# A change to a kernel

A Trainium2 kernel in raw Bass. Each change is traced through the code before it is run; then its result is given, and at the end why.

## The inputs

From the reference program:

~~~python
D_MODEL = 2048
BATCH = 1
SEQ = 256
DEPTH = 2
N_MIXERS = 2
N_HEADS = 16
HEAD_DIM = D_MODEL // N_HEADS
D_FF = 4 * D_MODEL
CONV_WIDTH = 3
Q_BLOCK = 128
N_ATTN_LAYERS = (DEPTH + 1) // 2
N_CONV_LAYERS = DEPTH // 2
N_MOD = 6
DEEPNORM_ALPHA = (2.0 * DEPTH) ** 0.25
DEEPNORM_BETA = (8.0 * DEPTH) ** -0.25
LN_EPS = 1e-5
MOD_INIT_SCALE = 0.1
kernel_name = "hybrid_stickbreak_shortconv_deepnorm_adaln"
_drawn_inputs = setup_inputs
def setup_inputs(seed: int = 0) -> dict:
    key = jax.random.key(seed)
    ks = jax.random.split(key, 20)
    d, f = D_MODEL, D_FF
    nrm = jax.random.normal
    x = nrm(ks[0], (BATCH, SEQ, d), jnp.float32)
    c = nrm(ks[1], (BATCH, d), jnp.float32)
    mod_w = nrm(ks[2], (DEPTH, d, N_MOD * d), jnp.float32) * (d ** -0.5) * MOD_INIT_SCALE
    mod_b = nrm(ks[3], (DEPTH, N_MOD * d), jnp.float32) * 0.01
    ln_g = 1.0 + 0.02 * nrm(ks[4], (DEPTH, 2, d), jnp.float32)
    ln_b = 0.02 * nrm(ks[5], (DEPTH, 2, d), jnp.float32)
    v_col_scale = jnp.concatenate([jnp.ones((2 * d,), jnp.float32),
                                   jnp.full((d,), DEEPNORM_BETA, jnp.float32)])
    attn_w_qkv = nrm(ks[6], (N_ATTN_LAYERS, d, 3 * d), jnp.float32) * (d ** -0.5) * v_col_scale
    attn_w_o = nrm(ks[7], (N_ATTN_LAYERS, d, d), jnp.float32) * (d ** -0.5) * DEEPNORM_BETA
    conv_w_in = nrm(ks[8], (N_CONV_LAYERS, d, 3 * d), jnp.float32) * (d ** -0.5)
    conv_w = nrm(ks[9], (N_CONV_LAYERS, CONV_WIDTH, d), jnp.float32) * (CONV_WIDTH ** -0.5)
    conv_b = nrm(ks[10], (N_CONV_LAYERS, d), jnp.float32) * 0.01
    conv_w_out = nrm(ks[11], (N_CONV_LAYERS, d, d), jnp.float32) * (d ** -0.5) * DEEPNORM_BETA
    mlp_w1 = nrm(ks[12], (DEPTH, d, f), jnp.float32) * (d ** -0.5) * DEEPNORM_BETA
    mlp_b1 = nrm(ks[13], (DEPTH, f), jnp.float32) * 0.01
    mlp_w2 = nrm(ks[14], (DEPTH, f, d), jnp.float32) * (f ** -0.5) * DEEPNORM_BETA
    mlp_b2 = nrm(ks[15], (DEPTH, d), jnp.float32) * 0.01
    return {"x": x, "c": c, "mod_w": mod_w, "mod_b": mod_b, "ln_g": ln_g, "ln_b": ln_b,
            "attn_w_qkv": attn_w_qkv, "attn_w_o": attn_w_o,
            "conv_w_in": conv_w_in, "conv_w": conv_w, "conv_b": conv_b, "conv_w_out": conv_w_out,
            "mlp_w1": mlp_w1, "mlp_b1": mlp_b1, "mlp_w2": mlp_w2, "mlp_b2": mlp_b2}
def setup_inputs(seed=0):
    import zlib
    import numpy as np
    out = dict(_drawn_inputs(seed))
    spreads = {}
    factors = {'mod_b': 5.646, 'conv_b': 8.0, 'mlp_b1': 8.0, 'mlp_b2': 5.372}
    for name, (base, spread) in spreads.items():
        noise = np.random.default_rng([zlib.crc32(name.encode()), seed]).standard_normal(out[name].shape)
        drawn = base * np.exp(spread * noise) if base else spread * noise
        out[name] = __import__('jax').numpy.asarray(drawn.astype(out[name].dtype))
    for name, factor in factors.items():
        out[name] = (out[name] * factor).astype(out[name].dtype)
    return out
~~~

## The kernel

This version passes the check below. Parts that the changes do not touch are left out, as marked.

~~~python
from contextlib import ExitStack
import numpy as np
import concourse.bass as bass
from concourse import mybir
F32 = mybir.dt.float32
F32R = mybir.dt.float32r
ALU = mybir.AluOpType
ACT = mybir.ActivationFunctionType
P = 128
CREDIT_RAW = 8
CREDIT_SPLIT = 4
CREDIT_BANKS = 2
CREDIT_STAGE = 2
SHIFT_M, SCALE_M, GATE_M, SHIFT_F, SCALE_F, GATE_F = range(6)
UNITS = 6
def build_trunk(nc, x, c, mod_w, mod_b, ln_g, ln_b, attn_w_qkv, attn_w_o,
                conv_w_in, conv_w, conv_b, conv_w_out, mlp_w1, mlp_b1, mlp_w2, mlp_b2, out):
    _, T, D = x.shape
    DEPTH = mod_w.shape[0]
    FF = mlp_w1.shape[2]
    KT = D // P
    TT = T // P
    HEADS = KT
    GC = 512
    GT = GC // P
    NCH = 8
    CK = KT // NCH
    NG = D // GC
    FC = FF // D
# ... lines 30 to 37 left out
    W_O = 3 * NG
    W_MLP = [W_O + NG, 0]
    W_CIN = W_MLP[0] + 2 * NG * FC
    W_COUT = W_CIN + 3 * NG
    W_MLP[1] = W_COUT + NG
    W_END = W_MLP[1] + 2 * NG * FC
    W_TAIL = [W_O, W_CIN - NG, W_COUT, W_END - NG]
# ... lines 45 to 49 left out
    UNIT_GROUPS = ([W_MLP[0] + f * 2 * NG + g for f in range(FC) for g in range(NG)]
                   + [W_CIN + i for i in range(3 * NG)]
                   + [W_MLP[1] + f * 2 * NG + g for f in range(FC) for g in range(NG)])
    QUADS = P // 32
    SWAP_DMAS = 16 * QUADS
    QUARTERS = KT // GT
# ... lines 56 to 61 left out
    CHUNKS = [(v, jj) for v, (_, _, jjs) in enumerate(VISITS) for jj in jjs]
    LAST_CHUNK = {v: n for n, (v, _) in enumerate(CHUNKS)}
    N_VISITS = len(VISITS)
    QC = QKV * PART_CH
    BANK0 = N_VISITS - W_O
    def goes_on(v):
        return LEADING <= v < 2 * LEADING or QKV + LEADING <= v < N_VISITS
    MODT = UNITS * KT
    RING = 5
    WIDE = 2 * GC
    WT = WIDE // P
    HALVES = D // WIDE
    UNIT_ORDER = [GATE_M, SHIFT_F, SCALE_F, GATE_F, UNITS + SHIFT_M, UNITS + SCALE_M, UNITS + SHIFT_F,
                  UNITS + SCALE_F, UNITS + GATE_M, UNITS + GATE_F]
    GATES = [GATE_M, GATE_F, UNITS + GATE_M, UNITS + GATE_F]
    STARTS = QUARTERS + 1
    N_BLOCKS = STARTS + HALVES * len(UNIT_ORDER)
    PAIRS = KT // 2
    START_TILES = 2 * PAIRS
    PART_OPS = 2 * PAIRS + 1
    def start_tiles(b):
        return slice(b * GT // 2, (b + 1) * GT // 2) if b < 2 else slice((b - 1) * GT, b * GT)
    def unit_of(b):
# ... lines 85 to 90 stand in the diff
        return max(i for i in range(b) if is_gate(i))
    def gates_split(b):
# ... lines 93 to 98 stand in the diff
        if i < START_TILES:
            return i // PAIRS * PART_OPS + 2 * (i % PAIRS + 1)
        return 2 * PART_OPS + i - START_TILES + 1
    def tile_loaded(i):
        return 16 * sum(2 if s < START_TILES else 1 for s in range(i % RING, i + 1, RING))
    def block_chained(b):
        return PART_OPS * (b + 1) if b < 2 else chained(KT * b - 1)
    AHEAD = 4
# ... lines 107 to 111 left out
    N_HEAD_TILES = sum(HEAD_TILES.values())
# ... lines 113 to 116 left out
    SUMS_AFTER = {18: 2, 38: 3, 52: 4, 69: 5, 82: 6, 92: 7, N_HEADS + 3: 9, N_HEADS + 20: 10}
    WRITE_AFTER = {20: 2, 42: 3, 56: 4, 73: 5, 86: 6, 96: 7, N_HEADS + 7: 9, N_HEADS + 26: 10}
# ... lines 119 to 129 left out
    def h_highs(n, t, q):
        return n * TT * NG + H_HIGH_ORDER.index((t, q)) + 1
    def h_lows(n, t, q):
        return n * TT * NG + H_LOW_ORDER.index((t, q)) + 1
    def room_for_tiles(n):
        w, j = divmod(n - SLOTS, NCH)
        if w == W_MLP[0] + 1 or w == W_CIN + 1 or w == W_MLP[1] + 1 or W_CIN + NG <= w < W_COUT and j not in (1, 3, 5):
# ... lines 137 to 145 stand in the diff
        room = sum(room_for_tiles(n) for n in range(n0, n1))
        assert last - first <= room
        for n in range(n0, n1):
            spread += room_for_tiles(n) * (last - first)
# ... lines 150 to 157 stand in the diff
    TILE_AT = [TILES_FIRST]
    for n in range(N_CHUNKS):
        TILE_AT.append(TILE_AT[-1] + TILES_OF[n] + (N_HEAD_TILES if n == N_HEADS - 1 else 0))
    assert TILE_AT[-1] == (N_BLOCKS - 1) * KT
    V_C, V_MODB, V_LNG = 0, KT, KT + DEPTH * MODT
    V_LNB = V_LNG + LNS * KT
    V_CW = V_LNB + LNS * KT
    V_CB = V_CW + 3 * KT
    V_B1 = V_CB + KT
    V_ALL = V_B1 + DEPTH * FF // P
    ctx = ExitStack()
    with ctx:
        def sb(name, shape, dt=F32):
            return ctx.enter_context(nc.sbuf_tensor(name, shape, dt))
        def sem(name):
            return ctx.enter_context(nc.semaphore(name))
        with ExitStack() as early:
            q_t = early.enter_context(nc.sbuf_tensor("q_t", [P, KT, T], F32))
            k_t = early.enter_context(nc.sbuf_tensor("k_t", [P, KT, T], F32))
            v_tok = early.enter_context(nc.sbuf_tensor("v_tok", [P, TT, D], F32))
            early.enter_context(nc.sbuf_tensor("under_res", [P, TT, D], F32))
        with ExitStack() as early:
            early.enter_context(nc.sbuf_tensor("under_hid", [P, 2, KT, T], F32R))
            spare_high = early.enter_context(nc.sbuf_tensor("spare_high", [P, SPARES, CK, GC], F32R))
            spare_low = early.enter_context(nc.sbuf_tensor("spare_low", [P, SPARES, CK, GC], F32R))
        hid_high = sb("hid_high", [P, KT, T], F32R)
        hid_low = sb("hid_low", [P, KT, T], F32R)
        y = sb("y", [P, KT, T])
        res = sb("res", [P, TT, D])
        h_high = sb("h_high", [P, KT, T], F32R)
        h_low = sb("h_low", [P, KT, T], F32R)
        raw = sb("raw", [P, NCH, CK, GC])
        w_high = sb("w_high", [P, SLOTS, CK, GC], F32R)
        w_low = sb("w_low", [P, SLOTS, CK, GC], F32R)
        mod_raw = sb("mod_raw", [P, RING, WIDE])
        mod_acc = sb("mod_acc", [P, 2, WIDE])
        gate_row = sb("gate_row", [P, D])
        stage = sb("stage", [P, 2, GT, T])
        with ExitStack() as before_tails:
            masked = before_tails.enter_context(nc.sbuf_tensor("masked", [P, P], F32R))
        gated = sb("gated", [P, GT, T + 2])
        ZC = T + P
# ... lines 200 to 206 stand in the diff
        vrow = sig_rows[:, 0:5 * P].rearrange("p (b n) -> p b n", b=5)
        vec = sb("vec", [P, V_ALL])
        mod = sb("mod", [P, DEPTH * MODT])
        cond = sb("cond", [P, 2, KT])
        coef = sb("coef", [P, LNS - 1, 3, KT])
        coef0 = sb("coef0", [P, KT])
        ident = sb("ident", [P, P])
        ones = sb("ones", [P, P], F32R)
        neg_ones = sb("neg_ones", [P, P])
# ... lines 216 to 221 stand in the diff
        BY_PE = 2
        root_diag = stage[:, 0, 0, 0:P]
        bank = [ctx.enter_context(nc.psum_tensor(f"bank{i}", [P, 512], F32)) for i in range(8)]
        mod_ps = bank[4]
        z_ps = [bank[(5, 6, 7, 0)[s % 4]] for s in range(HEADS - 1)] + [bank[4]]
        o_ps = [bank[2][:, 0:T], bank[3][:, 0:T]]
        x_ps = [bank[5], bank[6], bank[7], bank[4]]
# ... lines 229 to 240 left out
        H0_PIECES = [sum(len(h0_pieces(i)) for i in range(b + 1)) for b in range(STARTS)]
# ... lines 242 to 248 left out
        gate_in = sem("gate_in")
# ... lines 250 to 257 left out
        banks_free = sem("banks_free")
# ... lines 259 to 263 left out
        lifted = sem("lifted")
        pads = sem("pads")
        hidden_high = sem("hidden_high")
        squared = sem("squared")
        mod_chain = sem("mod_chain")
        gate_upper = sem("gate_upper")
        gate_split = sem("gate_split")
        mod_sums = sem("mod_sums")
# ... lines 272 to 277 stand in the diff
        cond_dve = sem("cond_dve")
        coefs = sem("coefs")
        h_act = sem("h_act")
        h0_high = sem("h0_high")
        h0_done = sem("h0_done")
        att_z, att_act, att_l = sem("att_z"), sem("att_act"), sem("att_l")
        att_sp, att_cum = sem("att_sp"), sem("att_cum")
        att_a, att_o = sem("att_a"), sem("att_o")
# ... lines 286 to 317 left out
        g_last, b_last = mod_rows_flat[:, 0:D], mod_rows_flat[:, D:2 * D]
        END = W_END - NG + NG - 1
        LAST = [w + NG - 1 for w in W_TAIL[:LNS - 1]]
        FIRST = [w + NG for w in W_TAIL[:LNS - 1]]
# ... lines 322 to 338 left out
            if n // NCH == END and n % NCH < SLOTS:
                halves = [t[:, :, :].rearrange("p k t -> p (k t)").rearrange("p (s c n) -> p s c n", s=SLOTS, c=CK)
                          for t in (h_high, h_low)]
                return halves[0][:, n % SLOTS], halves[1][:, n % SLOTS]
            slot = slot_of(n)
            if slot >= SLOTS:
                return spare_high[:, slot - SLOTS], spare_low[:, slot - SLOTS]
            return w_high[:, slot], w_low[:, slot]
# ... lines 347 to 352 stand in the diff
        feat = flat(stage[:, 1]).rearrange("p (a n s) -> p n a s", a=QUADS, s=32)
        def feat_of(m):
            return feat_quads[:, :, m * T // QUADS:(m + 1) * T // QUADS]
        def turned_h(q):
            return sig_rows[:, q * GC:(q + 1) * GC].rearrange("p (m t) -> p m t", m=GT)
        def cols(g):
            return slice(g * GC, (g + 1) * GC)
        def toks(t):
            return slice(t * P, (t + 1) * P)
        block = ctx.enter_context(nc.Block())
        @block.sync
        def _(sp_):
            mod_units = mod_rows[0].rearrange("p k (u n) -> p k u n", n=D)
            def weights(w):
                if w < W_MLP[0]:
                    return wo_rows, 0, (w - W_O) * GC
                if W_CIN <= w < W_COUT:
                    n, g = divmod(w - W_CIN, NG)
                    return cin_rows, 0, (1, 2, 0)[n] * D + g * GC
                if W_COUT <= w < W_MLP[1]:
                    return cout_rows, 0, (w - W_COUT) * GC
                layer = int(w >= W_MLP[1])
                f, g = divmod(w - W_MLP[layer], 2 * NG)
                if g < NG:
                    return w1_rows[layer], 0, f * D + g * GC
                return w2_rows[layer], f * KT, (g - NG) * GC
            def load_chunk(n):
                if n < N_O:
# ... lines 381 to 383 left out
                    src = qkv_rows[:, k:k + CK, g * GC:(g + 1) * GC]
                else:
                    rows, k0, col = weights(n // NCH)
                    k = k0 + CK * (n % NCH)
                    src = rows[:, k:k + CK, col:col + GC]
                sp_.wait_ge(raw_used, n + 1)
                sp_.dma_start(raw[:, n % NCH, :, :], src).then_inc(raw_in[n % NCH], 16)
            def load_tiles(i0, i1):
                for i in range(i0, i1):
                    b, k = divmod(i, KT)
                    if i >= RING:
                        sp_.wait_ge(mod_chain, chained(i - RING))
                    if b == 0:
                        part, pair = divmod(i, PAIRS)
                        part_cols = slice(part * GC // 2, (part + 1) * GC // 2)
                        for a in range(2):
                            sp_.dma_start(mod_raw[:, i % RING, a * GC:(a + 1) * GC].rearrange("p (u n) -> p u n", u=2),
                                          mod_units[:, 2 * pair + a, 0:2, part_cols]).then_inc(mod_in[i % RING], 16)
                    elif b < QUARTERS:
                        sp_.dma_start(mod_raw[:, i % RING, :].rearrange("p (a n) -> p a n", a=2),
                                      mod_units[:, k, 0:2, b * GC:(b + 1) * GC]).then_inc(mod_in[i % RING], 16)
                    else:
                        unit, half = unit_of(b + 1)
                        col = unit % UNITS * D + half * WIDE
                        sp_.dma_start(mod_raw[:, i % RING, :], mod_rows[unit // UNITS][:, k, col:col + WIDE]
# ... lines 409 to 411 left out
            sp_.dma_start(res[:, :, 0:GC], x_rows[:, :, 0:GC]).then_inc(x_in, 16)
# ... lines 413 to 417 left out
            for n in range(FIRST_STEP, N_HEADS + AHEAD):
                load_chunk(n)
                if n == X_LOAD:
                    sp_.dma_start(res[:, :, GC:D], x_rows[:, :, GC:D]).then_inc(x_in, 16)
# ... lines 422 to 428 left out
            load_tiles(TILE_AT[N_HEADS], TILE_AT[N_HEADS + AHEAD])
            def swap_quads(u):
                i = u - U_CIN
                if 0 < i <= NG:
                    sp_.wait_ge(y_copied, i)
                else:
                    sp_.wait_ge(post_done, CREDIT_STAGE + (u if i <= 0 else u - NG))
# ... lines 436 to 441 stand in the diff
            for n in range(N_HEADS + 2 * AHEAD, N_CHUNKS):
                load_chunk(n)
                upto = n + behind if n in swap_at else n
                load_tiles(tiles, TILE_AT[upto - AHEAD + 1])
                tiles = max(tiles, TILE_AT[upto - AHEAD + 1])
# ... lines 447 to 452 stand in the diff
                    if t == TT - 1 and q < BY_PE:
                        sp_.wait_ge(out_copied, q + 1)
                    else:
                        sp_.wait_ge(out_done, NG * t + q + 1 - (BY_PE if t == TT - 1 else 0))
                    sp_.dma_start(o_rows[:, t, cols(q)], res[:, t, cols(q)]).then_inc(out_dma, 16)
            sp_.wait_ge(out_dma, 16 * NG * TT)
        @block.gpsimd
        def _(pool):
# ... lines 461 to 478 left out
            def coefficients(n):
                half = n % 2
                g = vec[:, V_LNG + n * KT:V_LNG + (n + 1) * KT]
                b = vec[:, V_LNB + n * KT:V_LNB + (n + 1) * KT]
                k = coef[:, n]
                nl = (n + 1) // 2
                sh = nl * MODT + (SHIFT_M if half else SHIFT_F) * KT
                sc = sh + KT
                step(pool.tensor_scalar(k[:, SC1], mod[:, sc:sc + KT], 1.0, 1.0, ALU.add, ALU.mult))
                step(pool.tensor_tensor(k[:, A_], k[:, SC1], g, ALU.mult))
                step(pool.tensor_tensor(k[:, B_], k[:, SC1], b, ALU.mult))
                step(pool.tensor_tensor(k[:, B_], k[:, B_], mod[:, sh:sh + KT], ALU.add))
            need = [SCALE_F, UNITS + SCALE_M, UNITS + SCALE_F]
            for n in range(LNS - 1):
                pool.wait_ge(mod_done, mods_written(block_of(need[n])))
# ... lines 494 to 499 left out
        def _(act):
            batches = [
                [mod_b[0].rearrange("(k p) -> k p", p=P)],
                [mod_b[1].rearrange("(k p) -> k p", p=P)],
# ... lines 504 to 509 left out
            for b, parts in enumerate(batches):
                row = 0 if b else KT
                for part in parts:
                    n = part.shape[0]
                    act.dma_start(vrow[row:row + n, b, :], part).then_inc(small_in, 16)
                    row += n
            act.nop().then_inc(banks_free, CREDIT_BANKS)
            act.wait_ge(c_turned, 1)
            act.activation(cond[:, 0, :], c_ps, ACT.Exp, scale=-1.0).then_inc(cond_act, 1)
# ... lines 519 to 538 stand in the diff
                    b = GATE_AT[n]
                    act.wait_ge(mod_chain, block_chained(b))
                    if gates_split(b) > 1:
                        act.wait_ge(mod_sums, previous_gate(b) + 1)
                    act.activation(gate_high[:, :], mod_acc[:, b % 2, :], ACT.Copy).then_inc(gate_upper, 1)
                act.wait_ge(raw_in[n % NCH], n // NCH * 16 + 16)
                act.wait_ge(chunk_mult, free_after(n) + 1 + CREDIT_SPLIT)
                act.activation(chunk_slots(n)[0], raw[:, n % NCH], ACT.Copy).then_inc(high_done, 1)
            def highs(w, late=None, first=SLOTS, late_at=SLOTS + 2):
                for j in range(first, NCH):
                    high(w * NCH + j)
                    if late and j == late_at:
                        late()
# ... lines 552 to 571 left out
            def take_out(v):
                act.wait_ge(chunk_mult, LAST_CHUNK[v] + 1 + CREDIT_SPLIT)
                r, g, _ = VISITS[v]
                for src, dst in visit_banks(v):
                    ins = act.activation(dst, src, ACT.Copy,
                                         scale=ZSCALE if r == QUARTERS - 1 and g < NG else 1.0)
                ins.then_inc(parts_out if goes_on(v + 2) else banks_free, 1)
            def put_back(v):
                act.wait_ge(parts_out, sum(goes_on(u) for u in range(2, v + 1)))
                for dst, src in visit_banks(v):
                    ins = act.activation(dst, src, ACT.Copy)
                ins.then_inc(banks_free, 1)
            def make_h0(b):
                act.wait_ge(cond_dve, b + 4)
                act.wait_ge(turned, 5 + max(b, 1))
                for ks, rows in h0_pieces(b):
                    for t in range(ks.start, ks.stop):
                        act.activation(rows[:, t - ks.start, :], x_in_ps(t), ACT.Identity,
                                       scale=coef0[:, t:t + 1], bias=mod[:, t:t + 1]).then_inc(h_act, 1)
# ... lines 591 to 600 left out
            for n in range(1, N_O + SLOTS):
# ... lines 602 to 605 left out
                if n in visit_at:
                    v = visit_at[n]
                    take_out(v)
                    if goes_on(v + 2):
                        put_back(v + 2)
                if n == LEADING + 2:
                    make_h0(1)
                high(n)
# ... lines 614 to 620 stand in the diff
            for s in range(LEAD, HEADS + 2):
                if s < HEADS:
                    soft_log(s)
                attend(s - 2)
                if s >= 4:
                    output_high(s - 4)
            for o in range(HEADS - 2, HEADS):
                output_high(o)
            def make_h(n, t, q):
# ... lines 630 to 633 left out
                elif n:
# ... lines 635 to 653 left out
            def tail(n, before=None):
                w0 = W_TAIL[n]
                for g in range(NG - 1):
                    highs(w0 + g, None if g else before)
                    if n == LNS - 1 and g == 0:
                        act.wait_ge(mod_chain, block_chained(N_BLOCKS - 1))
# ... lines 660 to 688 left out
            def hidden_group(layer, f, g, late):
                highs(f * (2 * NG) + g + W_MLP[layer], late, SLOTS if f or g else NCH, NCH - 1)
# ... lines 691 to 694 left out
            def turned_hidden(layer, f, g):
                act.wait_ge(swapped, SWAP_DMAS * (f * NG + U_MLP[layer] + g + 1))
                b1 = V_B1 + layer * (FF // P)
                for m in range(GT):
                    at = f * KT + g * GT + b1 + m
                    ins = act.activation(feat_of(m), feat_of(m), ACT.Relu, bias=vec[:, at:at + 1])
# ... lines 701 to 704 left out
                if f == 0 and g == NG // 2:
                    act.wait_ge(res_done, 2 * TT * HALVES * (2 * layer + 1))
                act.activation(by_quads(hid_high[:, g * GT:(g + 1) * GT, :]), feat, ACT.Copy).then_inc(hidden_high, 1)
            def mlp(layer):
                for f in range(FC):
                    for g in range(NG):
                        hidden_group(layer, f, g, (lambda: turned_hidden(layer, f, g - 1)) if g else None)
                        if f == 0:
                            load_later(2 * layer, g)
                    if f < FC - 1:
                        for g in range(NG):
                            highs(f * (2 * NG) + g + W_MLP[layer] + NG,
                                  None if g else lambda: last_turned(layer, f))
                tail(2 * layer + 1, lambda: turned_hidden(layer, FC - 1, NG - 1))
            tail(0)
            mlp(0)
            def turned_conv(i):
                act.wait_ge(swapped, SWAP_DMAS * (U_CIN + i + 1))
# ... lines 723 to 730 stand in the diff
            act.wait_ge(ln_chain, 5 * (n * TT + t) + 5)
            act.activation(root_diag, ident[:], ACT.Identity, scale=roots[:, t, 1:2]).then_inc(diag_done, 1)
            for q in range(BY_PE):
                act.wait_ge(out_mult, q + 1)
                act.activation(res[:, t, cols(q)], bank[4 + q][:, :], ACT.Copy).then_inc(out_copied, 1)
        @block.vector
        def _(dve):
# ... lines 738 to 740 left out
            dve.tensor_scalar(cond[:, 0, :], cond[:, 0, :], 1.0, None, ALU.add).then_inc(cond_dve, 1)
# ... lines 742 to 746 left out
            def add_tiles(i0, i1):
                for i in range(i0, i1):
# ... lines 749 to 751 left out
                    if b == 0:
                        part, pair = divmod(i, PAIRS)
                        sums = [mod_acc[:, part, 0:GC], mod_acc[:, part, GC:WIDE]]
                        for a in range(2):
                            k = 2 * pair + a
                            if pair == 0:
                                dve.tensor_scalar(sums[a], rows[:, a * GC:(a + 1) * GC], cond[:, 1, k:k + 1], None,
                                                  ALU.mult).then_inc(mod_chain, 1)
                            else:
                                dve.wait_ge(mod_chain, chained(i - 1) - 1 + a)
                                dve.scalar_tensor_tensor(out=sums[a], in0=rows[:, a * GC:(a + 1) * GC],
                                                         scalar=cond[:, 1, k:k + 1], in1=sums[a],
                                                         op0=ALU.mult, op1=ALU.add).then_inc(mod_chain, 1)
                        if pair == PAIRS - 1:
                            dve.wait_ge(mod_chain, chained(i))
                            dve.tensor_tensor(sums[0], sums[0], sums[1], ALU.add).then_inc(mod_chain, 1)
                        continue
                    acc = mod_acc[:, (b + 1) % 2, :]
                    if k == 0:
                        dve.tensor_scalar(acc, rows, cond[:, 1, k:k + 1], None, ALU.mult).then_inc(mod_chain, 1)
                    else:
                        dve.wait_ge(mod_chain, chained(i - 1))
                        dve.scalar_tensor_tensor(out=acc, in0=rows, scalar=cond[:, 1, k:k + 1], in1=acc,
                                                 op0=ALU.mult, op1=ALU.add).then_inc(mod_chain, 1)
            def write_block(b):
                dve.wait_ge(mod_sums, b + 1)
                if not is_gate(b) and b > 1:
                    for i, ps in enumerate(turned_sums(b)):
                        dve.tensor_reduce(sums[:, i * GT:(i + 1) * GT], ps[:, :].rearrange("p (m n) -> p m n", m=GT),
                                          mybir.AxisListType.X, ALU.add).then_inc(mod_reduced, 1)
                    dve.wait_ge(mod_reduced, 2 * reduced(b))
                if b < STARTS:
# ... lines 784 to 786 left out
                    for part, unit in ((0, SHIFT_M), (1, SCALE_M)):
                        t = unit * KT + ks.start
                        dve.tensor_tensor(mod[:, t:t + n], (sums if b > 1 else mod_ps)[:, n * part:n * (part + 1)],
                                          vec[:, V_MODB + t:V_MODB + t + n], ALU.add).then_inc(mod_done, 1)
                    dve.wait_ge(mod_done, 2 * (b + 1))
                    dve.tensor_scalar(coef0[:, ks], mod[:, t:t + n], 1.0, 1.0, ALU.add, ALU.mult
                                      ).then_inc(cond_dve, 1)
                    return
                unit, half = unit_of(b)
                if is_gate(b):
                    dve.wait_ge(gate_in, 16 * (GATES.index(unit) + 1))
                    for i in range(2):
                        row = gate_row[:, half * WIDE + i * GC:half * WIDE + (i + 1) * GC]
                        dve.tensor_tensor(row, row, gate_ps[i][:, :], ALU.add).then_inc(gate_done, 1)
                    return
# ... lines 802 to 807 stand in the diff
                    dve.wait_ge(h0_high, H0_PIECES[b] - len(pieces) + i + 1)
                    dve.tensor_tensor(h_low[:, ks, :], rows, h_high[:, ks, :].bitcast(F32), ALU.subtract
                                      ).then_inc(h0_done, 1)
            def low(n):
                dve.wait_ge(high_done, n + 1)
                high, low_ = chunk_slots(n)
                dve.tensor_tensor(low_, raw[:, n % NCH], high.bitcast(F32), ALU.subtract).then_inc(raw_used, 1)
            def step(n):
                low(n)
                if n in GATE_AT:
                    b = GATE_AT[n]
                    dve.wait_ge(gate_upper, gates_split(b))
                    dve.tensor_tensor(gate_low[:, :], mod_acc[:, b % 2, :], gate_high[:, :].bitcast(F32), ALU.subtract
                                      ).then_inc(gate_split, 1)
# ... lines 822 to 827 stand in the diff
                for j in range(first, SLOTS + NCH):
                    if between and j == NCH:
                        between()
                    step(w * NCH + j)
                    if late and j == late_at:
                        late()
                    if each:
                        each(j - SLOTS)
# ... lines 836 to 847 left out
            def softplus(s):
# ... lines 849 to 851 left out
                dve.scalar_tensor_tensor(out=sp[s % 3], in0=z_ps[s][:, 0:ZC], scalar=0.0,
                                         in1=soft[s % 2], op0=ALU.max, op1=ALU.add).then_inc(att_sp, 1)
# ... lines 854 to 865 left out
                                      ALU.subtract).then_inc(att_lo, 1)
                if s == HEADS_WRITE:
                    write_block(HEADS_BLOCK)
                add_tiles(head_tile, head_tile + HEAD_TILES.get(s, 0))
                head_tile += HEAD_TILES.get(s, 0)
            def take(n, g, t):
                w = W_TAIL[n] + g
                if g == NG - 1 and t == 0:
# ... lines 874 to 880 stand in the diff
                    ins.then_inc(ln_tmp, 1)
                    dve.wait_ge(ln_tmp, n * NG + g + 1)
                else:
                    ins.then_inc(banks_free, 1)
                    dve.wait_ge(banks_free, BANK0 + CREDIT_BANKS + w + 1)
                rows = res[:, t, cols(g)]
                if n % 2 == 0:
                    ins = dve.scalar_tensor_tensor(out=rows, in0=rows, scalar=ALPHA, in1=scaled[:, t, :],
                                                   op0=ALU.mult, op1=ALU.add)
                else:
                    ins = dve.tensor_tensor(rows, rows, scaled[:, t, :], ALU.add)
# ... lines 892 to 897 left out
            def variance(n, t):
# ... lines 899 to 902 left out
                dve.tensor_scalar(roots[:, t, 0:1], moments[:, t, 1:2], EPS, 1.0, ALU.add, ALU.mult
                                  ).then_inc(ln_chain, 1)
                dve.wait_ge(ln_chain, first + 2)
            def newton(n, t):
# ... lines 907 to 912 left out
                dve.tensor_scalar(a, a, -0.5, 1.5, ALU.mult, ALU.add).then_inc(ln_chain, 1)
# ... lines 914 to 924 left out
            def residual(n, i):
                rows = res[:, i // HALVES % TT, i % HALVES * WIDE:(i % HALVES + 1) * WIDE]
                part = slice(i % HALVES * WIDE, (i % HALVES + 1) * WIDE)
                dve.wait_ge(rows_in, 32 * (n + 1))
                dve.wait_ge(xn_turned, (n + 1) * TT * NG)
                if i < TT * HALVES:
                    ins = dve.tensor_tensor(rows, rows, g_row[:, part], ALU.mult)
                else:
                    dve.wait_ge(res_done, 2 * TT * HALVES * n + i - TT * HALVES + 1)
                    ins = dve.tensor_tensor(rows, rows, b_row[:, part], ALU.add)
                ins.then_inc(res_done, 1)
            def tail(n, before=None):
                w0 = W_TAIL[n]
# ... lines 938 to 974 left out
            def turn_quads(u):
# ... lines 976 to 979 left out
                for t in range(TT):
                    ins = dve.transpose(turned_quads.rearrange("p c (m t s) -> p t m c s", m=GT, t=TT)[:, t],
                                        bank[2 * (u % 2) + t][:, :].rearrange("p (m s c) -> p m c s", m=GT, c=QUADS))
                ins.then_inc(banks_free, 1)
            def turned_hidden(layer, f, g):
                dve.wait_ge(hidden_high, f * NG + g + layer * NG * FC + 1)
                high = hid_high[:, g * GT:(g + 1) * GT, :].bitcast(F32)
                dve.tensor_tensor(by_quads(hid_low[:, g * GT:(g + 1) * GT, :]), feat, by_quads(high), ALU.subtract
# ... lines 988 to 994 stand in the diff
                                             in1=y_tok[:, t, cols(g)], op0=ALU.add, op1=ALU.mult
                                             ).then_inc(pre_tmp, 1)
                    dve.wait_ge(pre_tmp, (layer * NG + g) * TT + t + 1)
                    dve.scalar_tensor_tensor(out=rows, in0=rows, scalar=ALPHA, in1=scaled[:, t, :],
                                             op0=ALU.mult, op1=ALU.add)
            def up_group(layer, f, g):
                late = (lambda: turned_hidden(layer, f, g - 1)) if g else None
# ... lines 1002 to 1006 left out
                steps(f * (2 * NG) + g + W_MLP[layer], None, late, SLOTS + 4, each, SLOTS if f or g else NCH)
                turn_quads(U_MLP[layer] + f * NG + g)
            def down_group(layer, f, g):
# ... lines 1010 to 1013 left out
                for t in range(TT):
                    yt = y_tok[:, t, cols(g)]
                    ins = dve.tensor_tensor(yt, yt, bank[2 * (g % 2) + t][:, :], ALU.add)
                ins.then_inc(banks_free, 1)
# ... lines 1018 to 1026 left out
            def turned_conv(i):
# ... lines 1028 to 1045 left out
                for m in range(GT):
                    ins = dve.tensor_tensor(gated[:, m, 2:T + 2].rearrange("p (t a s) -> p t a s", t=TT, a=QUADS),
                                            feat[:, m * TT:(m + 1) * TT],
                                            y[:, g * GT + m, :].rearrange("p (t a s) -> p t a s", t=TT, a=QUADS),
# ... lines 1050 to 1052 left out
                for tap in (2, 1, 0):
                    for m in range(GT):
# ... lines 1055 to 1057 left out
                        src = gated[:, m, tap:tap + T]
                        dve.wait_ge(conv_step, g * steps_ + (1 if tap == 2 else 1 + (1 - tap) * GT + m + 1))
                        if tap == 2:
                            dve.tensor_scalar(yt, src, vec[:, at:at + 1], vec[:, cb:cb + 1], ALU.mult,
                                              ALU.add).then_inc(conv_step, 1)
                        else:
                            ins = dve.scalar_tensor_tensor(out=yt, in0=src, scalar=vec[:, at:at + 1], in1=yt,
                                                           op0=ALU.mult, op1=ALU.add)
# ... lines 1066 to 1068 left out
            for i in range(3 * NG):
                steps(W_CIN + i, None, (lambda: turned_conv(i - 1)) if i else None, SLOTS + 2,
# ... lines 1071 to 1076 left out
            for t in range(TT):
# ... lines 1078 to 1081 left out
                for q in range(NG):
# ... lines 1083 to 1090 left out
                    dve.scalar_tensor_tensor(out=rows, in0=rows, scalar=r, in1=b_last[:, cols(q)],
                                             op0=ALU.mult, op1=ALU.add).then_inc(out_done, 1)
        @block.tensor
        def _(pe):
# ... lines 1095 to 1101 left out
            for b, n in enumerate(rows):
# ... lines 1103 to 1138 left out
            def sum_mod(b):
                acc = mod_acc[:, b % 2, :]
                if is_gate(b):
                    pe.wait_ge(gate_split, gates_split(b))
                else:
                    pe.wait_ge(mod_chain, block_chained(b))
                if is_gate(b):
                    for i in range(2):
                        pe.matmul(gate_ps[i][:, :], ones[:], gate_high[:, cols(i)], start=True, stop=False)
                        ins = pe.matmul(gate_ps[i][:, :], ones[:], gate_low[:, cols(i)], start=False, stop=True)
                elif b > 1:
                    for t in range(WT):
                        dst = turned_sums(b)[t // GT][:, t % GT * P:(t % GT + 1) * P]
                        ins = pe.transpose(dst, acc[:, t * P:(t + 1) * P], ident[:])
                else:
                    for t in range(WT // 2):
# ... lines 1155 to 1157 left out
            def sum_after(n):
                if n in SUMS_AFTER:
                    sum_mod(SUMS_AFTER[n])
            pe.wait_ge(consts, 8)
            def scores(s):
# ... lines 1163 to 1165 left out
                elif s >= 4:
# ... lines 1167 to 1174 left out
            def sums(a):
# ... lines 1176 to 1181 left out
            def output(o):
                dst = o_ps[o % 2]
                if o == 0:
                    pe.wait_ge(banks_free, BANK0 + CREDIT_BANKS + W_O)
# ... lines 1186 to 1193 left out
            for n, (v, jj) in enumerate(CHUNKS):
                r, g, jjs = VISITS[v]
                if jj == jjs[0]:
                    pe.wait_ge(banks_free, v + 1)
# ... lines 1198 to 1215 left out
                if n in SCORES_AT:
                    if SCORES_AT[n] == LEAD - 1:
                        sums(0)
                        pe.wait_ge(mod_reduced, 2 * reduced(HEADS_BLOCK - 1))
                    scores(SCORES_AT[n])
            pe.wait_ge(banks_free, BANK0 + CREDIT_BANKS + W_O - 1)
# ... lines 1222 to 1229 left out
            def group(w, par, high, low, ready=None, ready_high=None):
                pe.wait_ge(banks_free, w + BANK0 + 1)
# ... lines 1232 to 1252 left out
            def last_group(n, par, high, low, ready=None):
                w = W_TAIL[n] + NG - 1
                pe.wait_ge(banks_free, w + BANK0 + 1)
# ... lines 1256 to 1280 left out
            def first_group(n):
                w = W_TAIL[n] + NG
                pe.wait_ge(banks_free, w + BANK0 + 1)
                for t in range(TT):
                    for j in range(SLOTS):
# ... lines 1286 to 1289 left out
                        elif j == SLOTS - 2:
# ... lines 1291 to 1295 left out
            def heads(s):
                if s < HEADS:
                    scores(s)
                if s < HEADS + 2:
                    sums(s - 2)
# ... lines 1301 to 1311 left out
            def tail(n, high, low, ready, first_ready, ready_high=None):
                w0 = W_TAIL[n]
# ... lines 1314 to 1335 left out
            for i in range(1, 3 * NG):
                group(W_CIN + i, i % 2, h_high, h_low)
# ... lines 1338 to 1351 left out
_INS = ["x", "c", "mod_w", "mod_b", "ln_g", "ln_b", "attn_w_qkv", "attn_w_o", "conv_w_in", "conv_w",
        "conv_b", "conv_w_out", "mlp_w1", "mlp_b1", "mlp_w2", "mlp_b2"]
def kernel(**inputs):
# ... lines 1355 to 1358 left out
    for name in _INS:
        a = np.ascontiguousarray(inputs[name])
        arrays[f"in_{name}"] = a
        args.append(nc.dram_tensor(f"in_{name}", a.shape, mybir.dt.from_np(a.dtype), kind="ExternalInput").ap())
    shape = inputs["x"].shape
    out = nc.dram_tensor("out", shape, F32, kind="ExternalOutput").ap()
# ... lines 1365 to 1367 left out
~~~

## The check

Each version is built for the chip and then run in the instruction-level simulator with its race detector on. The run must end, and the outputs must be finite and agree with the reference within bounds. A version can fail by a data race, a semaphore race, a deadlock, NaN or inf, wrong values, a read of memory that it has not written, or a refusal by the build. The simulator fills memory that was never written with NaN and refuses most reads of bytes that still belong to an earlier tile.

## Change 1, to the kernel above

~~~diff
--- before.py
+++ after.py
@@ -85,6 +85,7 @@
         return UNIT_ORDER[(b - STARTS) // HALVES], (b - STARTS) % HALVES
     def block_of(unit, half=HALVES - 1):
         return STARTS + HALVES * UNIT_ORDER.index(unit) + half
+    TURNED = STARTS + HALVES * UNIT_ORDER.index(GATE_F)
     def is_gate(b):
         return b >= STARTS and unit_of(b)[0] in GATES
     def previous_gate(b):
@@ -93,6 +94,8 @@
         return sum(is_gate(i) for i in range(b + 1))
     def reduced(b):
         return sum(not is_gate(i) for i in range(2, b + 1))
+    def gates_turned(b):
+        return sum(is_gate(i) for i in range(TURNED, b + 1))
     def mods_written(b):
         return 2 * STARTS + sum(not is_gate(i) for i in range(STARTS, b + 1))
     def chained(i):
@@ -137,9 +140,10 @@
             return 0
         return int(w not in UNIT_GROUPS or W_CIN <= w < W_COUT or j < NCH - 3)
     TILES_OF = [tiles_early(n) for n in range(N_MLP0)]
+    TURN_AT, PART_AT, FOLD_AT, MOD_AT, LINE_AT, ROW_AT = {}, {}, {}, {}, {}, {}
     done = TILES_FIRST + N_HEAD_TILES + sum(TILES_OF)
     for n0, n1, b1 in ((N_MLP0 + 2 * NCH + 4, W_TAIL[1] * NCH + 20, block_of(UNITS + SCALE_F)),
-                       (W_CIN * NCH + 2 * NCH + 4, W_COUT * NCH - 2, block_of(UNITS + GATE_M)),
+                       (W_CIN * NCH + 2 * NCH + 4, W_COUT * NCH - 10, block_of(UNITS + GATE_M)),
                        (W_MLP[1] * NCH + 2 * NCH + 4, W_MLP[1] * NCH + 160, block_of(UNITS + GATE_F))):
         first, last, spread = done, b1 * KT, 0
         TILES_OF += [0] * (n0 - len(TILES_OF))
@@ -150,8 +154,10 @@
             TILES_OF.append(spread // room - done + first)
             done += TILES_OF[n]
             if TILES_OF[n] and done % KT == 0:
-                late = 3 if is_gate(done // KT) else 0
-                SUMS_AFTER[n + late], WRITE_AFTER[n + late + 4] = done // KT, done // KT
+                b = done // KT
+                TURN_AT[n], PART_AT[n + 1], FOLD_AT[n + 2 + NCH], MOD_AT[n + 6] = b, b, b, b
+                if is_gate(b):
+                    LINE_AT[n + 7 + NCH], ROW_AT[n + 9 + NCH] = b, b
         assert done == last
     TILES_OF += [0] * (N_CHUNKS - len(TILES_OF))
     GATE_AT = {n: b for n, b in SUMS_AFTER.items() if is_gate(b)}
@@ -200,7 +206,9 @@
         sig_rows = stage[:, :, :, :].rearrange("p a g t -> p (a g t)")
         soft = [sig_rows[:, i * ZC:(i + 1) * ZC] for i in range(2)]
         sp = [sig_rows[:, (2 + i) * ZC:(3 + i) * ZC] for i in range(3)]
-        gate_high = sb("gate_high", [P, WIDE], F32R)
+        with ExitStack() as before_mlp:
+            gate_high = before_mlp.enter_context(nc.sbuf_tensor("gate_high", [P, WIDE], F32R))
+        turned_parts = sb("turned_parts", [P, WIDE])
         with ExitStack() as before_heads:
             gate_low = before_heads.enter_context(nc.sbuf_tensor("gate_low", [P, WIDE], F32R))
         probs = sb("probs", [P, 3, ZC])
@@ -216,6 +224,10 @@
         neg_tri = sb("neg_tri", [P, P], F32R)
         stats = sb("stats", [P, TT, NG, 6])
         sums = sb("sums", [P, WT])
+        part_sums = sb("part_sums", [P, QUADS * WT])
+        folded = sb("folded", [P, QUADS, WT])
+        gate_cols = sb("gate_cols", [P, WT])
+        gate_bias = sb("gate_bias", [P, len(GATES) - 1, HALVES, WT])
         moments = sb("moments", [P, TT, 2])
         roots = sb("roots", [P, TT, 3])
         SC1, A_, B_ = range(3)
@@ -272,6 +284,14 @@
         mod_reduced = sem("mod_reduced")
         mod_done = sem("mod_done")
         gate_done = sem("gate_done")
+        biases_in = sem("biases_in")
+        mod_turned = sem("mod_turned")
+        parts_summed = sem("parts_summed")
+        fold_in = sem("fold_in")
+        fold_used = sem("fold_used")
+        gate_formed = sem("gate_formed")
+        line_out = sem("line_out")
+        gate_rows = sem("gate_rows")
         turned = sem("turned")
         turned_out = sem("turned_out")
         cond_act = sem("cond_act")
@@ -347,6 +367,7 @@
         y_tok = flat(y[:, :, :]).rearrange("p (t d) -> p t d", t=TT)
         turned_quads = flat(stage[:, 0]).rearrange("p (c n) -> p c n", c=QUADS)
         feat_quads = flat(stage[:, 1]).rearrange("p (a n) -> p a n", a=QUADS)
+        gate_lines = nc.dram_tensor("gate_lines", (HALVES * (len(GATES) - 1), WIDE), F32, kind="Internal").ap()
         scaled = flat(gated[:, :, :])[:, 0:TT * GC].rearrange("p (t n) -> p t n", t=TT)
         def by_quads(t):
             return flat(t).rearrange("p (n a s) -> p n a s", a=QUADS, s=32)
@@ -436,6 +457,23 @@
                 sp_.wait_ge(banks_free, UNIT_GROUPS[u] + BANK0 + CREDIT_BANKS + 1)
                 for a in range(QUADS):
                     sp_.dma_start(feat_quads[:, a, :], turned_quads[32 * a:32 * (a + 1)]).then_inc(swapped, 16)
+            def fold_sums(b):
+                i = b - TURNED
+                sp_.wait_ge(parts_summed, i + 1)
+                if i:
+                    sp_.wait_ge(fold_used, i)
+                for a in range(QUADS):
+                    sp_.dma_start(folded[:, a, :], part_sums[32 * a:32 * (a + 1)]).then_inc(fold_in, 16)
+            def write_line(b):
+                i = gates_turned(b) - 1
+                sp_.wait_ge(gate_formed, i + 1)
+                sp_.dma_start(gate_lines[i].rearrange("(q m) -> q m", m=WT), gate_cols[:, :]).then_inc(line_out, 16)
+            def load_row(b):
+                i = gates_turned(b) - 1
+                sp_.wait_ge(line_out, 16 * (i + 1))
+                sp_.wait_ge(banks_free, BANK0 + CREDIT_BANKS + W_TAIL[i // HALVES] + NG)
+                sp_.dma_start(gate_row[:, i % HALVES * WIDE:(i % HALVES + 1) * WIDE],
+                              gate_lines[i].partition_broadcast(P)).then_inc(gate_rows, 16)
             behind = 2
             swap_at = {(w + 1) * NCH + SLOTS - 1 + NCH - behind: u for u, w in enumerate(UNIT_GROUPS)}
             tiles = TILE_AT[N_HEADS + AHEAD]
@@ -447,6 +485,12 @@
                 if n in swap_at:
                     assert tiles - RING <= TILE_AT[n + behind + 1 - NCH]
                     swap_quads(swap_at[n])
+                if n in FOLD_AT:
+                    fold_sums(FOLD_AT[n])
+                if n in LINE_AT:
+                    write_line(LINE_AT[n])
+                if n in ROW_AT:
+                    load_row(ROW_AT[n])
             o_rows = out[0].rearrange("(t p) d -> p t d", p=P)
             for t in range(TT):
                 for q in range(NG):
@@ -519,20 +563,22 @@
             act.wait_ge(turned, 5)
             act.activation(vec[:, 0:V_CW], bank[7][:, 0:V_CW], ACT.Copy).then_inc(turned_out, 1)
             act.activation(vec[:, V_CW:V_ALL], bank[6][:, 0:V_ALL - V_CW], ACT.Copy).then_inc(turned_out, 1)
-            def load_gate(n):
-                unit = GATES[n]
-                col = unit % UNITS * D
-                act.dma_start(gate_row[:, :], mod_b[unit // UNITS, col:col + D].partition_broadcast(P)
-                              ).then_inc(gate_in, 16)
+            def load_gate_biases():
+                for i, unit in enumerate(GATES):
+                    col = unit % UNITS * D
+                    src = mod_b[unit // UNITS, col:col + D]
+                    if i:
+                        act.dma_start(gate_bias[:, i - 1], src.rearrange("(h q m) -> q h m", h=HALVES, m=WT)
+                                      ).then_inc(biases_in, 16)
+                    else:
+                        act.dma_start(gate_row[:, :], src.partition_broadcast(P)).then_inc(gate_in, 16)
             def load_rows(n, g_dst, b_dst):
                 act.dma_start(g_dst, ln_g[n // 2, n % 2].partition_broadcast(P)).then_inc(rows_in, 16)
                 act.dma_start(b_dst, ln_b[n // 2, n % 2].partition_broadcast(P)).then_inc(rows_in, 16)
             def load_y(layer, t):
                 act.dma_start(y_tok[:, t, :], mlp_b2[layer].partition_broadcast(P)).then_inc(y_in, 16)
             def load_later(n, g):
-                if g == 1:
-                    load_gate(n + 1)
-                elif n % 2 == 0 and g == 2:
+                if n % 2 == 0 and g == 2:
                     load_y(n // 2, 0)
             def high(n):
                 if n in GATE_AT:
@@ -614,7 +660,7 @@
                 if n % QC == QC - 1 and n // QC + 1 < QUARTERS:
                     make_h0(n // QC + 2)
                 if n == QC:
-                    load_gate(0)
+                    load_gate_biases()
             def output_high(o):
                 act.wait_ge(att_o, o + 1)
                 act.activation(h_high[:, o, :], o_ps[o % 2], ACT.Copy).then_inc(att_hi, 1)
@@ -723,8 +769,6 @@
                 act.activation(by_quads(y[:, i * GT:(i + 1) * GT, :]), feat, ACT.Copy).then_inc(y_copied, 1)
             for i in range(3 * NG):
                 highs(W_CIN + i, (lambda: turned_conv(i - 1)) if 0 < i <= NG else None, SLOTS if i else NCH)
-                if i < NG:
-                    load_later(1, i)
             tail(2)
             mlp(1)
             n, t = LNS - 1, TT - 1
@@ -802,6 +846,41 @@
                 t = unit * KT + half * WT
                 dve.tensor_tensor(mod[:, t:t + WT], sums[:, 0:WT], vec[:, V_MODB + t:V_MODB + t + WT],
                                   ALU.add).then_inc(mod_done, 1)
+            def turn_sums(b):
+                cols_ = mod_acc[:, b % 2, :]
+                if is_gate(b):
+                    cols_ = cols_.rearrange("p (j c m) -> p c m j", c=QUADS, m=WT)
+                else:
+                    cols_ = cols_.rearrange("p (m j c) -> p c m j", c=QUADS, m=WT)
+                dve.wait_ge(mod_chain, block_chained(b))
+                dve.transpose(turned_parts[:, :].rearrange("p (c m j) -> p c m j", c=QUADS, m=WT), cols_
+                              ).then_inc(mod_turned, 1)
+            def sum_parts(b):
+                dve.wait_ge(mod_turned, b - TURNED + 1)
+                dve.tensor_reduce(part_sums[:, :], turned_parts[:, :].rearrange("p (n j) -> p n j", j=32),
+                                  mybir.AxisListType.X, ALU.add).then_inc(parts_summed, 1)
+            def finish_sums(b):
+                i = b - TURNED
+                unit, half = unit_of(b)
+                dve.wait_ge(fold_in, 16 * QUADS * (i + 1))
+                dve.tensor_reduce(sums[:, 0:WT], folded[:, :, :].rearrange("p a m -> p m a"),
+                                  mybir.AxisListType.X, ALU.add).then_inc(fold_used, 1)
+                dve.wait_ge(fold_used, i + 1)
+                if is_gate(b):
+                    dve.wait_ge(biases_in, 16 * (len(GATES) - 1))
+                    if gates_turned(b) > 1:
+                        dve.wait_ge(line_out, 16 * (gates_turned(b) - 1))
+                    dve.tensor_tensor(gate_cols[:, :], sums[:, 0:WT], gate_bias[:, GATES.index(unit) - 1, half],
+                                      ALU.add).then_inc(gate_formed, 1)
+                    return
+                t = unit * KT + half * WT
+                dve.tensor_tensor(mod[:, t:t + WT], sums[:, 0:WT], vec[:, V_MODB + t:V_MODB + t + WT],
+                                  ALU.add).then_inc(mod_done, 1)
+            def gate_ready(n):
+                if n:
+                    dve.wait_ge(gate_rows, 16 * HALVES * n)
+                else:
+                    dve.wait_ge(gate_done, 2 * HALVES)
             def low_h0(b):
                 pieces = h0_pieces(b)
                 for i, (ks, rows) in enumerate(pieces):
@@ -822,6 +901,12 @@
                 if n in WRITE_AFTER:
                     write_block(WRITE_AFTER[n])
                 add_tiles(TILE_AT[n], TILE_AT[n] + TILES_OF[n])
+                if n in TURN_AT:
+                    turn_sums(TURN_AT[n])
+                if n in PART_AT:
+                    sum_parts(PART_AT[n])
+                if n in MOD_AT:
+                    finish_sums(MOD_AT[n])
                 if n % QC == QC - 1 and n // QC + 1 < QUARTERS:
                     low_h0(n // QC + 2)
             def steps(w, between=None, late=None, late_at=SLOTS, each=None, first=SLOTS):
@@ -874,7 +959,7 @@
                     dve.wait_ge(half_mult, n + 1)
                 else:
                     dve.wait_ge(chunk_mult, w * NCH + CREDIT_SPLIT + NCH)
-                dve.wait_ge(gate_done, 2 * HALVES * (n + 1))
+                gate_ready(n)
                 ins = dve.scalar_tensor_tensor(out=scaled[:, t, :], in0=gate_row[:, cols(g)], scalar=1.0,
                                                in1=bank[2 * (g % 2) + t][:, :], op0=ALU.add, op1=ALU.mult)
                 if t == 0:
@@ -988,7 +1073,7 @@
                                   ).then_inc(post_done, 1)
             def gather(layer, g):
                 n = 2 * layer + 1
-                dve.wait_ge(gate_done, 2 * HALVES * (n + 1))
+                gate_ready(n)
                 for t in range(TT):
                     rows = res[:, t, cols(g)]
                     dve.scalar_tensor_tensor(out=scaled[:, t, :], in0=gate_row[:, cols(g)], scalar=1.0,
~~~

### Trace

1. The hunks, in the diff's order.
 - New index helpers: `TURNED`, `gates_turned`.
 - Schedule dicts `TURN_AT`, `PART_AT`, `FOLD_AT`, `MOD_AT`, `LINE_AT`, `ROW_AT` replace late entries of `SUMS_AFTER`/`WRITE_AFTER`. The second window ends at `W_COUT * NCH - 10`.
 - `gate_high` goes in a closed stack, and `turned_parts` follows it.
 - Four small SBUF tensors and eight semaphores are added, plus DRAM `gate_lines`.
 - Sync gains `fold_sums`, `write_line`, `load_row`.
 - ACT gets `load_gate_biases` for `load_gate`, and the conv `load_later` call goes.
 - DVE gains `turn_sums`, `sum_parts`, `finish_sums`, `gate_ready`, with calls in `step`, `take` and `gather`.

2. Numbering. `STARTS` is 5, and GATE_F has index 3, so `TURNED` = 5+2*3 = 11. `N_BLOCKS` = 25, so blocks 11 to 24 take the new path. Their gates are 11,12 (GATE_F), 21,22 and 23,24, giving `gates_turned(b)-1` = 0..5, and `gate_lines` has 6 rows. Blocks 5 and 6 (GATE_M) and 7 to 10 stay on PE through the literal entries of `SUMS_AFTER`. Tile block b-1 writes `mod_acc[:, b % 2]`, which is what `turn_sums(b)` reads.

3. Does the shortened window still hold 32 tiles? It runs from W_CIN*8+20 to +85, with SLOTS = 4 (h_high's 4096 elements split as s, 2, 512). Groups +2 and +3 give 16, groups +4 to +9 give 3 each = 18, and group +10 reaches j = 1, giving 1. The room is 35 on the printed conditions, against 352-320 = 32. The assert holds.

4. Space, in bytes per partition.
 - Six 16384 tensors make 98304; raw 32768 and w_high/w_low 32768 give 163840.
 - mod_raw 20480, mod_acc 8192, gate_row 8192 and stage 8192 give 208896.
 - gated 4128, gate_high 4096 and probs 4608 give 221728.
 - vec 2112, mod 768, cond 128, coef 576, coef0 64, four 512 constants, stats 192, sums 32 and moments/roots 40 give 227688.
 - The change adds 128+128+32+192 = 480, giving 228168, against 224 KiB = 229376.

 `turned_parts` is the size of the released `gate_high`, so it costs nothing. The old total already exceeds 208 KiB, so a DMA scratch of 16 KiB is evidently not taken from it. The sum is 1208 bytes under 229376.

5. Can `turned_parts` overwrite a live `gate_high`? ACT writes `gate_high` only for `GATE_AT`, now blocks 5 and 6. PE's last read precedes the mod_sums increment that `write_block(6)` awaits on DVE, and DVE itself reads `gate_high` before that. The first write to `turned_parts` is at block 11, later on DVE. Ordered.

6. Layout of the transpose. For gate blocks, `"p (j c m) -> p c m j"` makes 32x32 blocks over j, and column = 32j+8c+m. After the transpose and reduction, `part_sums[32a+j, 8c+m]` is the sum over quadrant a. The fold reads [32, 32] flat into [128, 8], so destination partition q = 4j+c, and column = 8q+m. `write_line` stores `(q m)`, so the line is in order, and `gate_bias` with `(h q m) -> q h m` matches. For units, column = 128m+4j+c = 128m+q, the layout `mod[:, t+m]` needs. Reduction over `a` completes the partition sum. The element-count match between differently shaped DMA sides is the form `swap_quads` has, with both flat orders contiguous within a partition. Values agree.

7. Is `mod_acc` complete before, and safe after? `turn_sums` waits `block_chained(b)`. The buffer is next written at tile block b+1, at least 16 steps later, since rooms are 0 or 1 and so at most one tile falls per step. `sum_parts` at n+1 waits `mod_turned`, so the read has finished. The PE waits dropped for those blocks protected only PE's own reads, now absent. Lines 749 to 751 are left out and no verdict rests on them.

8. Reuse of the small buffers. `part_sums` is rewritten at n'+1 with n' ≥ n+16, after `finish_sums` at n+6 waited `fold_in` 64*(i+1), the full four DMAs. The Trainium skill's DMA page says only the full count means landed, and the wait asks for exactly that. The next fold is issued after `fold_used` i, so no later fold can fill the count, and `folded` is free. `turned_parts` is safe since parts_summed was awaited by sync before that fold. `sums` is written, then `fold_used` is awaited before it is read.

9. `gate_cols`: for the second and later gates DVE waits `line_out` 16*(k-1) before overwriting. For k = 2 that is 16, line 0's full count. Line k cannot be in flight until `gate_formed`, so the counts cannot mix. `load_row` waits 16*(i+1) before reading DRAM.

10. Could sync and DVE stop each other? With block end n, the fold is at sync n+10, whose `load_chunk` needs `low(n+2)`; sums are ready at step n+1. Any swap at or before n+10 needs turn_quads after step n+4 at most. DVE waits for the fold at n+6. Tile loads at sync n+10 reach at most `TILE_AT[n+9]`, needing tiles five back, done by about n+3. No cycle. The line at sync n+15 needs step n+6, already passed by its own chunk wait.

11. `gate_row`: `load_row` waits `banks_free` ≥ BANK0+2+W_TAIL[i//2]+NG. In `take`, the group w = W_TAIL+NG-1 reaches BANK0+2+w+1, the same number, after the last gate read of tail i//2. So rows 0,1 follow tail 0, 2,3 follow tail 1, 4,5 follow tail 2. The consumers wait 32n: 32, 64, 96. For tail 2 the last row is at sync W_COUT*8-11+17 = W_COUT*8+6, requiring DVE step W_COUT*8-2, before tail 2's first take. For layer 1's gather, the last row is at or before sync W_MLP[1]*8+176. The calls to `gather` are left out; y must hold earlier down groups by then, which puts it near f = 3, at +192.

12. Other counts. `gate_ready(0)` waits 4, as before. `gate_in` still gets 16 for GATE_M. Biases need 48 and three DMAs give 48. From block `STARTS` on `mod_done` is incremented once per non-gate block, as `mods_written` counts. `load_later(1, i)` did only `load_gate`, so its loss removes nothing else. Transpose, reduce and add operands are SBUF fp32 starting at partition 0.

13. Weighing. No fault was found. The riskiest access is the broadcast into `gate_row` while an earlier tail may still read it; `sp_.wait_ge(banks_free, BANK0 + CREDIT_BANKS + W_TAIL[i // HALVES] + NG)` closes it. The residue is left-out lines and the builder's space limit. The forecast is a pass.

Verdict before the run: it passes the check (chance of passing: 84 in 100).

### Result

The version passed the check. It also gave the right result on a Trainium2 chip.

## Why change 1 passed

A near version failed with a semaphore race:

~~~text
SemaphoreRace: DVE (I-6779) waits for semaphore $104 gate_in >= 16, which can be met by Activation (I-2988) (incremented it to 16) and also by Activation (I-2991) (incremented it to 64): on hardware the wait may pass after either.
~~~

From that version to this one:

~~~diff
--- before.py
+++ after.py
@@ -285,4 +285,5 @@
         mod_done = sem("mod_done")
         gate_done = sem("gate_done")
+        biases_in = sem("biases_in")
         mod_turned = sem("mod_turned")
         parts_summed = sem("parts_summed")
@@ -569,5 +570,5 @@
                     if i:
                         act.dma_start(gate_bias[:, i - 1], src.rearrange("(h q m) -> q h m", h=HALVES, m=WT)
-                                      ).then_inc(gate_in, 16)
+                                      ).then_inc(biases_in, 16)
                     else:
                         act.dma_start(gate_row[:, :], src.partition_broadcast(P)).then_inc(gate_in, 16)
@@ -867,5 +868,5 @@
                 dve.wait_ge(fold_used, i + 1)
                 if is_gate(b):
-                    dve.wait_ge(gate_in, 16 * len(GATES))
+                    dve.wait_ge(biases_in, 16 * (len(GATES) - 1))
                     if gates_turned(b) > 1:
                         dve.wait_ge(line_out, 16 * (gates_turned(b) - 1))
~~~

The easiest place to break was `load_gate_biases`. It sends four DMAs from ACT back to back: the GATE_M row into `gate_row`, then the other three gates' biases into `gate_bias`. No wait stands between them. In `write_block` DVE needs only the first, and waits `gate_in` at `16 * (GATES.index(unit) + 1)`, which is 16 for GATE_M.

The near version counted all four on `gate_in`. Its message names a wait for 16 that I-2988 (to 16) and I-2991 (to 64) can both meet. Likely these are the row load and the last bias load, four consecutive ids. The Trainium skill's DMA page gives the rule: a DMA's 16 is a sum over engines that finish independently, and two DMAs in flight on one semaphore can fill each other's count. DVE could then add into a `gate_row` not fully landed.

Here the biases count on `biases_in`, so only the row load can bring `gate_in` to 16. The later wait for `16 * (len(GATES) - 1)` = 48 needs all three bias loads in full, so sharing among them is harmless. Before the change `load_gate` sent one row per call, with later calls placed in `load_later` from `mlp(0)` onwards. The near version on a chip: not run.

The trace in hindsight. The forecast was right. One detail is false: step 2 keeps blocks 7 to 10 on PE through the literal entries of `SUMS_AFTER`, but these have no entry for block 8; `write_block(HEADS_BLOCK)` appears to be its path. The verdict does not rest on it. Step 12 touches the deciding place, `gate_in` 16 and `biases_in` 48, but only as totals; it never asks whether a bias load could meet the 16, which is what the separate semaphore prevents. Step 9 does ask that of `line_out`, and step 8 of `fold_in`.

Recounted: 228168 bytes, 1208 under 229376; room 35 for 32 tiles; q = 4j+c; waits 32, 64, 96. All hold. The pass settles the space doubt and the layout of the fold. Step 7 left the omitted lines of `add_tiles` open, and step 11 rested partly on the omitted calls of `gather`.

To carry over. When a change sends several DMAs back to back and one consumer waits for only the first, check that no other DMA in flight increments that semaphore, unless its increment is ordered after that wait or after the first DMA's increments; a wait for the full total of all of them may share one.
